# A change to a kernel

A Trainium2 kernel in raw Bass. Each change is traced through the code before it is run; then its result is given, and at the end why.

## The inputs

From the reference program:

~~~python
D_MODEL = 1024
BATCH = 1
SEQ = 512
DEPTH = 2
CHUNK = 64
Q_BLOCK = 128
DIFF_HEADS = 4
DIFF_QK_DIM = 64
DIFF_V_DIM = 2 * DIFF_QK_DIM
DIFF_QK_WIDTH = DIFF_HEADS * 2 * DIFF_QK_DIM
DIFF_WIDTH = DIFF_HEADS * DIFF_V_DIM
SSM_WIDTH = D_MODEL - DIFF_WIDTH
SSM_GROUP = 16
SSM_GROUPS = SSM_WIDTH // SSM_GROUP
SSM_STATE = 64
EVEN_IN = 2 * DIFF_QK_WIDTH + DIFF_WIDTH + SSM_WIDTH
FOX_HEAD_DIM = 64
FOX_HEADS = D_MODEL // FOX_HEAD_DIM
FOX_IN = 3 * D_MODEL + FOX_HEADS
D_FF = 4 * D_MODEL
ROPE_THETA = 10000.0
LN_EPS = 1e-5
RMS_EPS = 1e-6
DEEPNORM_ALPHA = (2 * DEPTH) ** 0.25
DEEPNORM_BETA = (8 * DEPTH) ** -0.25
N_EVEN = (DEPTH + 1) // 2
N_ODD = DEPTH // 2
kernel_name = "hybrid_diffattn_s5_fox_deepnorm"
~~~

The reference program's inputs, by name, type and shape:

~~~text
x: float32 [1, 512, 1024]
ab_w_in: float32 [1, 1024, 2048]
ab_lambda: float32 [1, 4, 64]
ab_subln_g: float32 [1, 4, 128]
ssm_a_re: float32 [1, 32, 64]
ssm_a_im: float32 [1, 32, 64]
ssm_log_dt: float32 [1, 32]
ssm_b_re: float32 [1, 32, 64, 16]
ssm_b_im: float32 [1, 32, 64, 16]
ssm_c_re: float32 [1, 32, 16, 64]
ssm_c_im: float32 [1, 32, 16, 64]
ssm_d: float32 [1, 512]
ssm_glu_w: float32 [1, 512, 512]
ssm_glu_b: float32 [1, 512]
ab_w_out: float32 [1, 1024, 1024]
fox_w_in: float32 [1, 1024, 3088]
fox_b_f: float32 [1, 16]
fox_w_out: float32 [1, 1024, 1024]
ln1_g: float32 [2, 1024]
ln1_b: float32 [2, 1024]
ffn_w1: float32 [2, 1024, 4096]
ffn_w2: float32 [2, 4096, 1024]
ln2_g: float32 [2, 1024]
ln2_b: float32 [2, 1024]
~~~

## The kernel

This version passes the check below. Parts that the changes do not touch are left out, as marked.

~~~python
import math
from contextlib import ExitStack
import numpy as np
import concourse.bass as bass
from concourse import mybir
F32 = mybir.dt.float32
F32R = mybir.dt.float32r
BF16 = mybir.dt.bfloat16
I32 = mybir.dt.int32
ALU = mybir.AluOpType
ACT = mybir.ActivationFunctionType
AX = mybir.AxisListType
P = 128
D = 1024
S = 512
KB = D // P
TT = S // P
D_FF = 4 * D
SLAB_K = 4
COLS = 512
HEADS_STAGE = 8
DH = 64
ALPHA = 4.0 ** 0.25
LN_EPS = 1e-5
# ... lines 25 to 28 left out
GCH = 16
NSTATE = 64
L = 8
NCH = S // L
# ... lines 33 to 42 stand in the diff
G_U, G_Q, G_K, G_V, G_GLU, G_OUT0, G_MLP0, G_L1, G_OUT1, G_MLP1 = 0, 1, 2, 3, 4, 5, 7, 31, 37, 39
def event_table():
    order = [(g, 2 * g + kh, kh) for g in (G_U, G_Q, G_K, G_V) for kh in range(2)]
# ... lines 46 to 54 left out
    for g, n, ends in order:
# ... lines 56 to 63 left out
EVAC_DVE_LN = [8, 72, 80, 144]
CHUNK_EVENTS = 13
def wait(eng, sem, value, r=0, per=0):
# ... lines 67 to 71 left out
def trunk(nc, t):
    with ExitStack() as ctx:
        def sb(name, shape, dt=F32):
            return ctx.enter_context(nc.sbuf_tensor(name, shape, dt))
        def sem(name):
            return ctx.enter_context(nc.semaphore(name))
# ... lines 78 to 82 left out
        slab_hi = sb("slab_hi", [P, 2, SLAB_K, COLS], F32R)
        slab_lo = sb("slab_lo", [P, 2, SLAB_K, COLS], F32R)
        act_f32 = float32_over("act_f32", 2 * KB * S)
        act_hi = sb("act_hi", [P, KB, S], F32R)
        act_lo = sb("act_lo", [P, KB, S], F32R)
# ... lines 88 to 92 left out
        const = sb("const", [P, C_MASK0])
        consth = sb("consth", [P, 3, P], BF16)
        sgn = sb("sgn", [P, 1])
        small = sb("small", [P, S_N])
        stats = sb("stats", [P, TT, 12])
        mv = sb("mv", [P, TT, 2])
        lns = sb("lns", [P, 5, TT])
        gw_hi = sb("gw_hi", [P, KB, 16], F32R)
        gw_lo = sb("gw_lo", [P, KB, 16], F32R)
        arena = sb("arena", [P, 17920])
        def view(off, *shape):
            n = int(np.prod(shape))
            assert off + n <= 17920
            v = arena[:, off:off + n]
            if len(shape) == 2:
                return v.rearrange("p (a b) -> p a b", a=shape[0])
            if len(shape) == 3:
                return v.rearrange("p (a b c) -> p a b c", a=shape[0], b=shape[1])
            return v
# ... lines 112 to 118 stand in the diff
        e_buf = view(8192, 4, S)
        pt_buf = view(10240, 2, S)
        q_slot = view(11264, 2, S)
        o_stage = view(12288, TT, P)
# ... lines 123 to 125 left out
        z_rec = view(13344, 16)
        coef = view(13360, 16)
        lam = view(13376, 8)
        rms = view(13384, 5, TT)
# ... lines 130 to 138 stand in the diff
        rot_c = view(10240, 2, S)
        consth_f = view(12288, 2, P)
        v_nat = acc[:, 0:2, :].rearrange("p a (b n) -> p (a b) n", n=COLS)
        tmp_a = view(8192, 2, S)
        tmp_b = view(9216, 2, S)
        banks = [ctx.enter_context(nc.psum_tensor(f"bank{i}", [P, 512], F32)) for i in range(8)]
        def norm_bank(k):
            return banks[(k + 4) % 8]
        def bank_set(g):
            return banks[4 * (g % 2):4 * (g % 2) + 4]
# ... lines 149 to 151 left out
        pe_event = sem("pe_event")
# ... lines 153 to 159 left out
        act_ready = sem("act_ready")
        relu_done = sem("relu_done")
        hid_hi_done = sem("hid_hi_done")
        sq_done = sem("sq_done")
        hid_ready = sem("hid_ready")
        dve_step = sem("dve_step")
# ... lines 166 to 172 stand in the diff
        ln_split = sem("ln_split")
        row_in = sem("row_in")
        acc_init = sem("acc_init")
# ... lines 176 to 179 left out
        at_q, at_s, at_m, at_e, at_p, at_t, at_c, at_v, at_z, at_o, at_sq, at_n, at_x = (
            sem("at_" + n) for n in ("q", "s", "m", "e", "p", "t", "c", "v", "z", "o", "sq", "n", "x"))
        at_ns = sem("at_ns")
# ... lines 183 to 190 stand in the diff
        fx_q, fx_s, fx_m, fx_e, fx_t, fx_c, fx_v, fx_o, fx_x, fx_h = (sem("fx_" + n) for n in "qsmetcvoxh")
        xt = acc[:, :, :].rearrange("p a (b n) -> p (a b) n", n=S)
        u_t = view(13824, 4, S)
        b_ri, b_ir = view(15872, GROUPS, GCH), view(16384, GROUPS, GCH)
        c_ri, c_ir = view(16896, GROUPS, GCH), view(17408, GROUPS, GCH)
        HG = GROUPS // 2
# ... lines 197 to 238 left out
        def slab_source(n):
            if n < SL_OUT0:
                col = {SL_U: 3, SL_Q: 0, SL_K: 1, SL_V: 2}[n - n % 2]
                return w_src(t["ab_w_in"], n % 2, col * COLS)
            if n == SL_GLU:
                return w_src(t["ssm_glu_w"], 0, 0)
            if n < SL_MLP0:
                kh, h = ((n - SL_OUT0) // 2, 0) if n < SL_OUT0 + 3 else (n - SL_OUT0 - 3, 1)
                return w_src(t["ab_w_out"], kh, h * COLS)
            if n < SL_OUT1:
                j = n - SL_L1
                half, part, kh = j // 6, (j % 6) // 2, j % 2
                return w_src(t["fox_w_in"], kh, part * D + half * COLS)
            j = n - SL_OUT1
            return w_src(t["fox_w_out"], j % 2, (j // 2) * COLS)
# ... lines 254 to 280 left out
        def _(sp):
            def slab(n, src, r=0, per=0):
                wait(sp, slab_hi_ready, n - 1, r, per)
                wait(sp, slab_lo_ready, n - 1, r, per)
                sp.dma_start(slab_raw[:, n % 2, :, :], src).then_inc(slab_landed[n % 2], 16)
# ... lines 286 to 296 left out
            sp.dma_start(small[:, :], t["small"]).then_inc(ssm_in, 16)
            sp.dma_start(sgn[:, :], t["const"][:, C_SGN:C_SGN + 1], allow_slow_non_contiguous=True).then_inc(ssm_in, 16)
# ... lines 299 to 301 left out
            sp.dma_start(const[:, :], t["const"][:, 0:C_MASK0]).then_inc(const_in, 16)
            sp.dma_start(view(15872, 4, GROUPS * GCH), t["ssm_bc"]).then_inc(bc_in, 16)
            slab(2, slab_source(2))
            slab(3, slab_source(3))
            sp.dma_start(consth_f, t["const"][:, C_MASK0:C_CC]).then_inc(const_in, 16)
            sp.dma_start(rot_c[:, :, :], t["const"][:, C_CC:C_SGN].rearrange("p (a n) -> p a n", a=2)).then_inc(rope_in, 16)
            sp.dma_start(sub_g[:, :], t["ab_subln_g"].rearrange("a h v -> a (h v)").broadcast_to([P, S])).then_inc(subg_in, 16)
            sp.dma_start(lam_in[:, :, :], t["ab_lambda"].broadcast_to([P, 4, DH])).then_inc(lam_dma, 16)
# ... lines 310 to 316 left out
            slab(SL_L1, slab_source(SL_L1))
            slab(SL_L1 + 1, slab_source(SL_L1 + 1))
            sp.dma_start(gate_w[:, :, :], t["fox_w_in"].rearrange("(k p) n -> p k n", p=P)[:, :, 3 * D:3 * D + 16]).then_inc(gate_in, 16)
            def decay_rows(half):
# ... lines 321 to 330 stand in the diff
            for n in range(SL_L1 + 8, SL_MLP1):
                slab(n, slab_source(n))
            with sp.Fori(0, 3) as r:
                mlp_slabs(1, SL_MLP1, r)
# ... lines 335 to 340 left out
        def _(pe):
            mm = nc.tensor.matmul
            def three(out, a_hi, a_lo, b_hi, b_lo, first, last):
                mm(out, a_hi, b_hi, start=first, stop=False)
                mm(out, a_hi, b_lo, start=False, stop=False)
                return mm(out, a_lo, b_hi, start=False, stop=last)
            def slab_wait(n, r=0):
                wait(pe, slab_hi_ready, n + 1, r, 8)
                wait(pe, slab_lo_ready, n + 1, r, 8)
            def weights_left(g, n, kh, nk, r=0, a=None, out_set=None):
                slab_wait(n, r)
                a_hi, a_lo = a or (act_hi, act_lo)
                for c in range(4):
                    for k in range(SLAB_K):
                        cs = slice(c * P, (c + 1) * P)
                        ins = three(bank_set(g)[c][:, :], slab_hi[:, n % 2, k, cs], slab_lo[:, n % 2, k, cs],
                                    a_hi[:, kh * SLAB_K + k, :], a_lo[:, kh * SLAB_K + k, :],
                                    kh == 0 and k == 0, kh == nk - 1 and k == SLAB_K - 1)
                    if kh == nk - 1:
# ... lines 360 to 365 stand in the diff
                for tt in range(TT):
                    for k in range(SLAB_K):
                        ts = slice(tt * P, (tt + 1) * P)
                        ins = three(bank_set(g)[tt][:, :], a_hi[:, base + k, ts], a_lo[:, base + k, ts],
                                    slab_hi[:, n % 2, k, :], slab_lo[:, n % 2, k, :],
                                    kh == 0 and k == 0, kh == nk - 1 and k == SLAB_K - 1)
                    if kh == nk - 1:
                        ins.then_inc(pe_event, 1)
                if kh < nk - 1:
                    ins.then_inc(pe_event, 1)
            def swap_rotary(g, j):
                for c in range(4):
                    pe.wait_ge(rot_copied, 4 * j + c + 1)
                    mm(bank_set(g)[c][:, :], swap32, rot_x[:, c, :], start=True, stop=True).then_inc(rot_swapped, 1)
            act = (act_hi, act_lo)
            for kh in range(2):
                pe.wait_ge(act_ready, 4 * kh + 4)
# ... lines 383 to 390 left out
            for q in range(8):
# ... lines 392 to 397 left out
                for g in range(4):
                    src = f_half[q // 4][:, ((q % 4) * 4 + g) * P:((q % 4) * 4 + g + 1) * P]
                    ins = nc.tensor.transpose(bank_set(G_Q)[q % 4][:, g * P:(g + 1) * P], src, ident)
                ins.then_inc(ss_tr, 1)
# ... lines 402 to 409 left out
            def diff_head(r, first, last):
                def S_(i):
# ... lines 412 to 414 left out
                    for m in range(2):
                        ks = k_all[0:DH, bass.ds(r * 2 + (2 * (i // TT) + m), 1), 0:n].rearrange("p a n -> p (a n)")
                        ins = scores(banks[2 * (i % 2) + m], q_slot[0:DH, m, n - P:n], ks, i % TT, 0)
                    ins.then_inc(at_s, 1)
                def T_(i):
                    wait(pe, at_p, i + 1, r, 4)
                    wait(pe, at_c, i - 1, r, 4)
                    for j in range(i + 1):
                        ins = nc.tensor.transpose(banks[4 + i % 2][:, j * P:(j + 1) * P],
                                                  e_buf[:, 2 * (i % 2), j * P:(j + 1) * P], ident)
                    ins.then_inc(at_t, 1)
                def V_(i):
                    wait(pe, at_c, i + 1, r, 4)
                    wait(pe, at_o, i, r, 4)
                    for j in range(i % TT + 1):
                        vs = v_nat[:, j, bass.ds(r * P + (i // TT) * P, P)]
                        ins = mm(banks[6][:, 0:P], pt_buf[:, i % 2, j * P:(j + 1) * P], vs,
                                 start=(j == 0), stop=(j == i % TT))
                    ins.then_inc(at_v, 1)
                def X_(k):
                    wait(pe, at_n, TT * (k + 1), r, TT)
                    wait(pe, act_ready, 8 + k, r, 1)
                    for i in range(TT):
                        ins = nc.tensor.transpose(banks[7][:, i * P:(i + 1) * P], o_stage[:, i, :], ident)
# ... lines 439 to 454 left out
            def impulse_responses():
                pe.wait_ge(at_e, 32)
                for q in range(8):
# ... lines 458 to 461 left out
                    for g in range(4):
                        rhs = ca_half[q // 4][:, ((q % 4) * 4 + g) * P:((q % 4) * 4 + g + 1) * P]
                        ins = mm(banks[q % 4][0:GCH, g * P:(g + 1) * P], bb1[:, 4 * q + g, :], rhs, start=True, stop=True)
# ... lines 465 to 484 left out
            for b in range(NB):
                for g in range(b * GB, (b + 1) * GB):
                    col = (g - b * GB) * NCH
                    lhs = f_half[g // HG][:, (g % HG) * P:(g % HG + 1) * P]
                    ins = mm(banks[b][:, col:col + NCH], lhs, u8[:, g, :], start=True, stop=True)
                ins.then_inc(ss_s, 1)
# ... lines 491 to 494 left out
            for b in range(NB):
# ... lines 496 to 500 left out
                for g in range(b * GB, (b + 1) * GB):
# ... lines 502 to 504 left out
                    ins = mm(out, ca_half[g // HG][:, (g % HG) * P:(g % HG + 1) * P], x_buf[:, g, :],
                             start=False, stop=True)
                ins.then_inc(ss_y, 1)
# ... lines 508 to 511 left out
            pe.wait_ge(act_ready, 16)
# ... lines 513 to 515 left out
            def norm_transposes(l):
                pe.wait_ge(evac_dve, EVAC_DVE_LN[l] - 4)
                for i in range(TT):
                    pe.wait_ge(xhat_ready, 4 * l + i + 1)
                    for k in range(KB):
                        if i == 0 and k >= 4:
                            pe.wait_ge(evac_dve, EVAC_DVE_LN[l] + k - 7)
                        ins = nc.tensor.transpose(norm_bank(k)[:, i * P:(i + 1) * P],
                                                  resid[:, i, k * P:(k + 1) * P], ident)
                        if i == TT - 1:
                            ins.then_inc(ln_psum, 1)
            def mlp(g0, n0, r, d0, h0, ready):
                for c in range(2):
                    g, n, rr = g0 + 3 * c, n0 + 4 * c, r
# ... lines 530 to 537 stand in the diff
                    for half in range(2):
                        if half:
                            wait(pe, relu_done, h0 + 4 * c + 4, rr, 8)
                            slab_wait(n + 3, rr)
                        for k in range(SLAB_K):
                            if half == 0:
                                wait(pe, hid_ready, h0 + 4 * c + k + 1, rr, 8)
                            for tt in range(TT):
                                ts = slice(tt * P, (tt + 1) * P)
                                ins = three(bank_set(g + 1 + half)[tt][:, :], hid_hi[:, k, ts], hid_lo[:, k, ts],
                                            slab_hi[:, (n + 2 + half) % 2, k, :], slab_lo[:, (n + 2 + half) % 2, k, :],
                                            k == 0, k == SLAB_K - 1)
# ... lines 550 to 558 stand in the diff
                def S_(j):
                    hh, i = j // TT, j % TT
                    wait(pe, fx_q, 8 * half + hh + 1, r, 2)
                    wait(pe, fx_e, u0 + j - 3, r, 8)
                    ks = k_all[0:DH + 2, bass.ds(r * 2 + hh, 1), 0:P * (i + 1)].rearrange("p a n -> p (a n)")
                    scores(banks[j % 4], q_slot[0:DH + 2, hh % 2, i * P:(i + 1) * P], ks, i, 1).then_inc(fx_s, 1)
                def T_(j):
                    wait(pe, fx_e, u0 + j + 1, r, 8)
                    wait(pe, fx_c, u0 + j - 1, r, 8)
                    for b in range(j % TT + 1):
                        ins = nc.tensor.transpose(banks[4 + j % 2][:, b * P:(b + 1) * P],
                                                  e_buf[:, j % 4, b * P:(b + 1) * P], ident)
                    ins.then_inc(fx_t, 1)
                def V_(j):
                    wait(pe, fx_c, u0 + j + 1, r, 8)
                    wait(pe, fx_o, u0 + j, r, 8)
                    for b in range(j % TT + 1):
                        vs = v_nat[:, b, bass.ds(r * P + (j // TT) * DH, DH)]
                        ins = mm(banks[6][:, 0:DH], pt_buf[:, j % 2, b * P:(b + 1) * P], vs,
                                 start=(b == 0), stop=(b == j % TT))
                    ins.then_inc(fx_v, 1)
                def X_(k):
                    wait(pe, fx_o, u0 + 8 * (k + 1), r, 8)
                    wait(pe, act_ready, 32 + 4 * half + k, r, 1)
                    for i in range(TT):
                        ins = nc.tensor.transpose(banks[7][:, i * P:(i + 1) * P], o_stage[:, i, :], ident)
                    ins.then_inc(fx_x, 1)
# ... lines 586 to 596 left out
                if last:
                    V_(7)
                    X_(0)
# ... lines 600 to 625 stand in the diff
                weights_right(g0 + 2, n0 + 4, 0, 2, act, 0)
                weights_right(g0 + 2, n0 + 5, 1, 2, act, SLAB_K)
                pe.wait_ge(evac_act, 4 + 4 * half + 4)
# ... lines 629 to 632 left out
                fox_pair_pe(half, 3, False, True)
            pe.wait_ge(act_ready, 40)
            for h in range(2):
# ... lines 636 to 644 stand in the diff
            def step(self, ins):
                self.count += 1
                ins.then_inc(self.sem, 1)
            def settle(self):
                wait(self.eng, self.sem, self.count, self.r, self.per)
            def pipelined(self, n, per_body, body):
                body(0, True, False)
                start = self.count
                with self.eng.Fori(1, n - 1) as r:
                    self.count, self.r, self.per = start - per_body, r, per_body
                    body(r, False, False)
                    assert self.count == start, self.count - start
                self.count, self.r, self.per = start + (n - 2) * per_body, 0, 0
                body(n - 1, False, True)
        @block.vector
        def _(dve):
            st = Steps(dve, dve_step)
            tt_, ts_, stt = nc.vector.tensor_tensor, nc.vector.tensor_scalar, nc.vector.scalar_tensor_tensor
            def split(n, r=0):
                wait(dve, slab_hi_ready, n + 1, r, 8)
                tt_(slab_lo[:, n % 2, :, :], slab_raw[:, n % 2, :, :], slab_hi[:, n % 2, :, :].bitcast(F32),
                    ALU.subtract).then_inc(slab_lo_ready, 1)
# ... lines 667 to 669 left out
            def do(ins):
                st.step(ins)
                st.settle()
# ... lines 673 to 769 left out
            for kb in range(2):
                ks = slice(4 * kb, 4 * kb + 4)
                dve.wait_ge(stem_hi, kb + 1)
                tt_(act_lo[:, ks, :], xt[:, ks, :], act_hi[:, ks, :].bitcast(F32), ALU.subtract).then_inc(act_ready, 4)
# ... lines 774 to 806 left out
            rotary(G_Q, 0, q_all)
            split(6)
            split(7)
# ... lines 810 to 817 stand in the diff
                st.step(stt(tmp, tmp, -0.5, x, ALU.mult, ALU.mult))
                st.settle()
                return stt(out, tmp, 1.5, y, ALU.add, ALU.mult)
            def diff_head(r, first, last):
# ... lines 822 to 837 left out
                def C_(i):
# ... lines 839 to 841 left out
                    nc.vector.tensor_copy(pt_buf[:, i % 2, 0:n], banks[4 + i % 2][:, 0:n]).then_inc(at_c, 1)
# ... lines 843 to 858 left out
                def L_(k):
                    wait(dve, at_ns, k + 1, r, 1)
                    tt_(act_lo[:, bass.ds(r + k, 1), :], banks[7][:, :].unsqueeze(1),
                        act_hi[:, bass.ds(r + k, 1), :].bitcast(F32), ALU.subtract).then_inc(act_ready, 1)
# ... lines 863 to 866 left out
                for i in range(TT):
# ... lines 868 to 876 left out
                    if i == 3 and not first:
                        L_(-1)
                if last:
# ... lines 880 to 886 stand in the diff
                    dve.wait_ge(ss_scan, b)
                dve.wait_ge(ss_sw, b + 1)
                st.step(tt_(work1, s_buf[:, bs, :], e_cos[:, bs, :], ALU.mult))
                st.step(tt_(work2, banks[4 + b][:, :].rearrange("p (g c) -> p g c", g=GB), e_sin[:, bs, :], ALU.mult))
# ... lines 891 to 895 left out
            def entering_states(b):
# ... lines 897 to 905 left out
                tt_(x_buf[:, bs, 1:NCH], work3[:, :, 0:n], work4[:, :, 0:n], ALU.subtract).then_inc(ss_x, 1)
# ... lines 907 to 924 left out
            for b in range(4):
                dve.wait_ge(glu_hi, b + 1)
                tt_(hid_lo[:, b, :], y_t[:, b, :], hid_hi[:, b, :].bitcast(F32), ALU.subtract).then_inc(glu_rhs, 1)
            for b in range(4):
# ... lines 929 to 934 left out
                tt_(act_lo[:, 4 + b, :], tmp_b[:, b % 2, :], act_hi[:, 4 + b, :].bitcast(F32), ALU.subtract).then_inc(act_ready, 1)
            def evac_and_norm(l, evac):
                for i in range(TT):
                    evac(i)
                    dve.wait_ge(evac_dve, EVAC_DVE_LN[l] - TT + i + 1)
                    for h in range(2):
# ... lines 941 to 954 stand in the diff
                stt(acc[:, i, cs], resid[:, i, cs], ALPHA, bank_set(g)[i][:, :], ALU.mult, ALU.add).then_inc(evac_dve, 1)
            def out_projection(l, g0, n0):
                split(n0 + 2)
# ... lines 958 to 965 stand in the diff
            out_projection(0, G_OUT0, SL_OUT0 + 1)
            def norm_split(l):
                for k in range(KB):
# ... lines 969 to 971 left out
                    tt_(act_lo[:, k, :], tmp_a[:, k % 2, :], act_hi[:, k, :].bitcast(F32), ALU.subtract).then_inc(act_ready, 1)
            def mlp(g0, n0, h0, r, norm=None):
                for c in range(2):
                    g, n = g0 + 3 * c, n0 + 4 * c
                    split(n + 2, r)
                    for k in range(4):
                        wait(dve, relu_done, h0 + 4 * c + k + 1, r, 8)
                        tt_(tmp_b[:, k % 2, :], tmp_a[:, k % 2, :], tmp_a[:, k % 2, :], ALU.mult).then_inc(sq_done, 1)
                        wait(dve, sq_done, h0 + 4 * c + k + 1, r, 8)
                        wait(dve, hid_hi_done, h0 + 4 * c + k + 1, r, 8)
                        tt_(hid_lo[:, k, :], tmp_b[:, k % 2, :], hid_hi[:, k, :].bitcast(F32),
                            ALU.subtract).then_inc(hid_ready, 1)
# ... lines 984 to 990 stand in the diff
                        def evac(i):
                            wait(dve, pe_event, BANK_EVENT[g + 1 + half, i], r, 2 * CHUNK_EVENTS)
                            cs = slice(half * COLS, (half + 1) * COLS)
                            tt_(acc[:, i, cs], acc[:, i, cs], bank_set(g + 1 + half)[i][:, :], ALU.add).then_inc(evac_dve, 1)
# ... lines 995 to 1000 stand in the diff
                                evac(i)
            norm_split(0)
            mlp(G_MLP0, SL_MLP0, 0, 0)
            with dve.Fori(1, 3) as r:
                mlp(G_MLP0, SL_MLP0, 0, r)
            mlp(G_MLP0, SL_MLP0, 0, 3, norm=1)
# ... lines 1007 to 1021 stand in the diff
                    wait(dve, fx_s, u0 + j + 1, r, 8)
                    nc.vector.tensor_reduce(neg_max[:, j % 8:j % 8 + 1], banks[j % 4][:, 0:P * (j % TT + 1)],
                                            AX.X, ALU.max, negate=True).then_inc(fx_m, 1)
                def C_(j):
# ... lines 1026 to 1028 left out
                    nc.vector.tensor_copy(pt_buf[:, j % 2, 0:n], banks[4 + j % 2][:, 0:n]).then_inc(fx_c, 1)
                def O_(j):
# ... lines 1031 to 1034 left out
                    cs = slice((j // TT) % 2 * DH, ((j // TT) % 2 + 1) * DH)
                    ts_(o_stage[:, j % TT, cs], banks[6][:, 0:DH], z_rec[:, j % 8:j % 8 + 1], None,
                        ALU.mult).then_inc(fx_o, 1)
                def L_(k):
                    wait(dve, fx_h, 4 * half + k + 1, r, 1)
                    hi, lo, b0 = (hid_hi, hid_lo, 0) if half == 0 else (act_hi, act_lo, 4)
                    tt_(lo[:, bass.ds(r + (k + b0), 1), :], banks[7][:, :].unsqueeze(1),
                        hi[:, bass.ds(r + (k + b0), 1), :].bitcast(F32), ALU.subtract).then_inc(act_ready, 1)
# ... lines 1043 to 1045 left out
                for j in range(8):
# ... lines 1047 to 1052 left out
                    if j == 3 and not first:
                        L_(-1)
                if last:
                    O_(7)
# ... lines 1057 to 1063 stand in the diff
                    dve.wait_ge(pe_event, BANK_EVENT[g0 + 1, c])
                    st.step(nc.vector.tensor_copy(k_all[0:DH, 2 * c, :], bank_set(g0 + 1)[c][0:DH, :]))
                    nc.vector.tensor_copy(k_all[0:DH, 2 * c + 1, :], bank_set(g0 + 1)[c][DH:P, :]).then_inc(evac_k1, 1)
# ... lines 1067 to 1084 left out
        def _(sc):
            act = nc.scalar.activation
            def split(n, r=0):
                if isinstance(r, int):
                    sc.wait_ge(slab_landed[n % 2], 16 * ((n + 8 * r) // 2 + 1))
                else:
                    wait(sc, slab_landed[n % 2], 16 * (n // 2 + 1), r, 64)
                if n >= 2:
                    wait(sc, pe_event, SLAB_EVENT[n - 2], r, 2 * CHUNK_EVENTS)
                act(slab_hi[:, n % 2, :, :], slab_raw[:, n % 2, :, :], ACT.Copy).then_inc(slab_hi_ready, 1)
            for kb in range(2):
                ks = slice(4 * kb, 4 * kb + 4)
                sc.wait_ge(xt_in[kb], 16)
                act(act_hi[:, ks, :], xt[:, ks, :], ACT.Copy).then_inc(stem_hi, 1)
# ... lines 1099 to 1131 left out
            def diff_head(r, first, last):
                def E_(i):
                    n = P * (i % TT + 1)
                    for m in range(2):
# ... lines 1136 to 1138 left out
                        act(e_buf[:, 2 * (i % 2) + m, 0:n], banks[2 * (i % 2) + m][:, 0:n], ACT.Exp,
                            bias=neg_max[:, col:col + 1], accum_out=z_sum[:, col:col + 1]).then_inc(at_e, 1)
# ... lines 1141 to 1185 left out
            for b in range(4):
                sc.wait_ge(pe_event, BANK_EVENT[G_GLU, b])
                if b > 1:
                    sc.wait_ge(glu_full, b - 1)
                act(tmp_a[:, b % 2, :], bank_set(G_GLU)[b][:, :], ACT.Sigmoid,
                    bias=small[:, S_GLUB + b:S_GLUB + b + 1]).then_inc(glu_sig, 1)
                sc.wait_ge(glu_full, b + 1)
                act(act_hi[:, 4 + b, :], tmp_b[:, b % 2, :], ACT.Copy).then_inc(glu_act, 1)
# ... lines 1194 to 1200 stand in the diff
            def norm_hi(l):
                for k in range(KB):
                    sc.wait_ge(ln_psum, 8 * l + k + 1)
                    act(act_hi[:, k, :], norm_bank(k)[:, :], ACT.Identity,
                        scale=small[:, S_LNG + 8 * l + k:S_LNG + 8 * l + k + 1],
                        bias=small[:, S_LNB + 8 * l + k:S_LNB + 8 * l + k + 1]).then_inc(act_hi_done, 1)
            def mlp(g0, n0, h0, r, norm=None):
                for c in range(2):
                    g, n = g0 + 3 * c, n0 + 4 * c
                    split(n + 2, r)
                    for k in range(4):
                        m = h0 + 4 * c + k + 1
                        wait(sc, pe_event, BANK_EVENT[g, k], r, 2 * CHUNK_EVENTS)
                        wait(sc, sq_done, m - 2, r, 8)
                        wait(sc, hid_hi_done, m - 2, r, 8)
                        act(tmp_a[:, k % 2, :], bank_set(g)[k][:, :], ACT.Relu).then_inc(relu_done, 1)
                        wait(sc, relu_done, m, r, 8)
                        act(hid_hi[:, k, :], tmp_a[:, k % 2, :], ACT.Square).then_inc(hid_hi_done, 1)
                    split(n + 3, r)
                    ends = norm is not None and c == 1
                    if norm != 3 or not ends:
                        split(n + 4, r)
                    if ends:
                        normalise(norm, 0)
                    if norm != 3 or not ends:
                        split(n + 5, r)
                    if ends:
                        normalise(norm, 1)
# ... lines 1229 to 1233 left out
            with sc.Fori(1, 3) as r:
                mlp(G_MLP0, SL_MLP0, 0, r)
            mlp(G_MLP0, SL_MLP0, 0, 3, norm=1)
# ... lines 1237 to 1246 stand in the diff
                    wait(sc, fx_x, 4 * half + k + 1, r, 1)
                    hi, b0 = (hid_hi, 0) if half == 0 else (act_hi, 4)
                    act(hi[:, bass.ds(r + (k + b0), 1), :], banks[7][:, :].unsqueeze(1), ACT.Copy).then_inc(fx_h, 1)
                for j in range(8):
# ... lines 1251 to 1255 left out
                    if j == 4 and not first:
                        H_(-1)
                if last:
# ... lines 1259 to 1265 stand in the diff
                    act(q_all[0:DH, 2 * c + 1, :], bank_set(g0)[c][DH:P, :], ACT.Copy, scale=DH ** -0.5).then_inc(evac_q1, 1)
                split(n0 + 3)
                split(n0 + 4)
                split(n0 + 5)
                split(n0 + 6)
                for i in range(TT):
                    sc.wait_ge(pe_event, BANK_EVENT[g0 + 2, i])
                    act(v_nat[:, i, :], bank_set(g0 + 2)[i][:, :], ACT.Copy).then_inc(evac_act, 1)
# ... lines 1274 to 1289 left out
        def _(pool):
# ... lines 1291 to 1331 left out
            pool.wait_ge(act_ready, 8)
# ... lines 1333 to 1339 left out
            pool.wait_ge(pe_event, SLAB_EVENT[SL_V + 1])
# ... lines 1341 to 1353 left out
            def rows_in(l):
                st.settle()
                for j, name in enumerate(("g", "b")):
# ... lines 1357 to 1366 stand in the diff
                    st.settle()
                    nc.gpsimd.tensor_tensor(acc[:, i, :], acc[:, i, :], ln_row[:, 1, :], ALU.add).then_inc(acc_init, 1)
            pool.wait_ge(act_ready, 16)
# ... lines 1370 to 1375 stand in the diff
                st.settle()
                nc.gpsimd.tensor_tensor(resid[:, i, :], resid[:, i, :], ln_row[:, 1, :], ALU.add).then_inc(resid_ready, 1)
# ... lines 1378 to 1384 left out
                with pool.Fori(1, 4) as r:
                    q_slots(fx_q, fx_s, 8, DH + 2, (32 * half - 4, 32 * half), r)
# ... lines 1387 to 1392 stand in the diff
                st.settle()
                nc.gpsimd.tensor_tensor(acc[:, i, :], acc[:, i, :], ln_row[:, 1, :], ALU.add).then_inc(out_ready_pool, 1)
ROPE_THETA = 10000.0
def constants():
    c = np.zeros((P, C_N), np.float32)
    i = np.arange(P)
# ... lines 1399 to 1405 stand in the diff
    ang = np.arange(S, dtype=np.float32)[:, None] * inv[None, :]
    cos, sin = np.cos(ang).T.astype(np.float32), np.sin(ang).T.astype(np.float32)
    c[:, C_CC:C_CC + S] = np.tile(cos, (4, 1))
# ... lines 1409 to 1411 left out
def kernel(**inputs):
# ... lines 1413 to 1420 left out
    def per_state(v):
        return _np.concatenate([v.T, v.T])
    ln_g = _np.stack([a["ln1_g"], a["ln2_g"]], 1)
    ln_b = _np.stack([a["ln1_b"], a["ln2_b"]], 1)
# ... lines 1425 to 1431 stand in the diff
    arrays = {
        "x": a["x"], "xt": a["x"][0].T.reshape(KB, P, S).transpose(1, 0, 2), "const": constants(), "small": small,
# ... lines 1434 to 1448 left out
~~~

## The check

Each version is built for the chip and then run in the instruction-level simulator with its race detector on. The run must end, and the outputs must be finite and agree with the reference within bounds. A version can fail by a data race, a semaphore race, a deadlock, NaN or inf, wrong values, a read of memory that it has not written, or a refusal by the build. The simulator fills memory that was never written with NaN and refuses most reads of bytes that still belong to an earlier tile. The race detector takes semaphore waits and drains, with what follows from them, as order. Queue order serves between TensorE's matmuls and transposes, except in the row-tile case below; on another engine it does not order a compute instruction's write after an earlier compute instruction's read, whatever the distance. It also counts as data races, when nothing orders them, two engines on one PSUM bank and 32-partition quadrant, reads included; two matmuls from different row tiles of one tiling mode into one bank and quadrant; and two Pool instructions in which different Q7 cores both read or both write the same 16 partitions, the cores being counted from each operand's start partition. A wait on an engine's compute instruction covers its earlier compute instructions. Most reads of SBUF or PSUM bytes last written under another tensor's name are refused, padding included.

## Change 1, to the kernel above

~~~diff
--- before.py
+++ after.py
@@ -33,10 +33,10 @@
 GB = 8
 NB = GROUPS // GB
 KD = 2 * L - 1
-C_ID, C_SW64, C_SW32, C_TRI, C_MASK0, C_MASK1, C_CC, C_SS, C_SGN = 0, 128, 256, 384, 896, 1024, 1152, 1664, 2176
-C_N = 2177
+C_ID, C_SW64, C_SW32, C_MASK0, C_MASK1, C_CC, C_SS, C_SGN = 0, 128, 256, 384, 512, 640, 1152, 1664
+C_N = 1665
 S_LNG, S_LNB, S_ARE, S_AIM, S_LDT, S_D, S_GLUB, S_BF = 0, 32, 64, 96, 128, 160, 164, 168
-S_N = 184
+S_N = 169
 SL_U, SL_Q, SL_K, SL_V, SL_OUT0, SL_GLU, SL_MLP0 = 0, 2, 4, 6, 8, 9, 13
 SL_L1 = 45
 SL_OUT1, SL_MLP1, SL_END = 57, 61, 93
@@ -112,7 +112,6 @@
         ident = const[:, C_ID:C_ID + P]
         swap64 = const[:, C_SW64:C_SW64 + P]
         swap32 = const[:, C_SW32:C_SW32 + P]
-        tri = const[:, C_TRI:C_TRI + S]
         ident_h, mask_h = consth[:, 0, :], [consth[:, 1, :], consth[:, 2, :]]
         q_all = view(0, 8, S)
         k_all = view(4096, 8, S)
@@ -130,9 +129,10 @@
         lam_in = view(13440, 4, DH)
         lam_pr = view(13696, 2, DH)
         sq_scr = sb("sq_scr", [P, P])
-        logf = view(13824, 4, TT, 16)
-        fcum = view(14080, 2, S)
-        gate_w = view(15104, KB, 16)
+        logf = view(10240, 2, S)
+        fcum = view(14208, 2, S)
+        ones = view(12288, S)
+        gate_w = view(13824, KB, 16)
         ln_row = view(15232, 2, D)
         rot_x = acc[:, 2:4, :].rearrange("p a (b n) -> p (a b) n", n=S)
         rot_t = view(8192, 2, S)
@@ -166,7 +166,7 @@
         act_step = sem("act_step")
         pool_step = sem("pool_step")
         ln_var = sem("ln_var")
-        ln_rstd = sem("ln_rstd")
+        ln_rstd = [sem("ln_rstd_pool"), sem("ln_rstd_dve")]
         xhat_ready = sem("xhat_ready")
         ln_psum = sem("ln_psum")
         ln_full = sem("ln_full")
@@ -183,8 +183,8 @@
         lam_dma, lam_sum, lam_exp, lam_done, subg_in = (
             sem("lam_dma"), sem("lam_sum"), sem("lam_exp"), sem("lam_done"), sem("subg_in"))
         rope_in = sem("rope_in")
-        gate_in, gate_mm, gate_z, gate_log, gate_cum, gate_row = (
-            sem("gate_in"), sem("gate_mm"), sem("gate_z"), sem("gate_log"), sem("gate_cum"), sem("gate_row"))
+        gate_in, gate_mm, gate_z, gate_cum = (
+            sem("gate_in"), sem("gate_mm"), sem("gate_z"), sem("gate_cum"))
         decay_in, ones_set = sem("decay_in"), sem("ones_set")
         gate_w_split, gate_w_hi = sem("gate_w_split"), sem("gate_w_hi")
         evac_q1, evac_k1 = sem("evac_q1"), sem("evac_k1")
@@ -321,10 +321,12 @@
                 hs = slice(8 * half, 8 * half + 8)
                 sp.dma_start(q_all[DH:DH + 1, :, :], fcum[hs, 0, :]).then_inc(decay_in, 16)
                 sp.dma_start(k_all[DH + 1:DH + 2, :, :], fcum[hs, 1, :]).then_inc(decay_in, 16)
+            slab(SL_L1 + 2, slab_source(SL_L1 + 2))
+            slab(SL_L1 + 3, slab_source(SL_L1 + 3))
             sp.wait_ge(ones_set, 2)
             sp.wait_ge(gate_cum, 2)
             decay_rows(0)
-            for n in range(SL_L1 + 2, SL_L1 + 8):
+            for n in range(SL_L1 + 4, SL_L1 + 8):
                 slab(n, slab_source(n))
             sp.wait_ge(fx_s, 32)
             decay_rows(1)
@@ -360,6 +362,15 @@
                         ins.then_inc(pe_event, 1)
                 if kh < nk - 1:
                     ins.then_inc(pe_event, 1)
+            def weights_left_first(g, n, base):
+                slab_wait(n)
+                for j in range(SLAB_K):
+                    pe.wait_ge(act_ready, base + j + 1)
+                    for c, k in [(c, j) for c in range(j)] + [(j, k) for k in range(j + 1)]:
+                        cs = slice(c * P, (c + 1) * P)
+                        ins = three(bank_set(g)[c][:, :], slab_hi[:, n % 2, k, cs], slab_lo[:, n % 2, k, cs],
+                                    act_hi[:, k, :], act_lo[:, k, :], k == 0, False)
+                ins.then_inc(pe_event, 1)
             def weights_right(g, n, kh, nk, a, base, r=0):
                 slab_wait(n, r)
                 a_hi, a_lo = a
@@ -530,8 +541,12 @@
                     dv = d0 + 8 * c
                     wait(pe, evac_dve, dv - 4, rr, 16)
                     for kh in range(2):
-                        if isinstance(r, int) and r == 0 and c == 0:
-                            pe.wait_ge(act_ready, ready + 4 * kh)
+                        first = isinstance(r, int) and r == 0 and c == 0
+                        if first and kh == 0:
+                            weights_left_first(g, n, ready)
+                            continue
+                        if first:
+                            pe.wait_ge(act_ready, ready + KB)
                         weights_left(g, n + kh, kh, 2, rr)
                     wait(pe, evac_dve, dv, rr, 16)
                     slab_wait(n + 2, rr)
@@ -550,9 +565,9 @@
                                 if k == SLAB_K - 1:
                                     ins.then_inc(pe_event, 1)
             norm_transposes(0)
-            mlp(G_MLP0, SL_MLP0, 0, 8, 0, 20)
+            mlp(G_MLP0, SL_MLP0, 0, 8, 0, 16)
             with pe.Fori(1, 4) as r:
-                mlp(G_MLP0, SL_MLP0, r, 8, 0, 20)
+                mlp(G_MLP0, SL_MLP0, r, 8, 0, 16)
             norm_transposes(1)
             def fox_pair_pe(half, r, first, last):
                 u0 = 32 * half
@@ -600,26 +615,22 @@
             def decay_gate():
                 pe.wait_ge(gate_in, 16)
                 pe.wait_ge(gate_w_split, 2)
-                pe.wait_ge(act_ready, 32)
-                for i in range(TT):
-                    ts = slice(i * P, (i + 1) * P)
-                    for k in range(KB):
-                        ins = three(banks[0][:, i * 16:(i + 1) * 16], act_hi[:, k, ts], act_lo[:, k, ts],
-                                    gw_hi[:, k, :], gw_lo[:, k, :], k == 0, k == KB - 1)
+                for k in range(KB):
+                    ins = three(banks[0][0:16, :], gw_hi[:, k, :], gw_lo[:, k, :],
+                                act_hi[:, k, :], act_lo[:, k, :], k == 0, k == KB - 1)
                 ins.then_inc(gate_mm, 1)
-                pe.wait_ge(gate_log, 1)
-                for i in range(TT):
-                    ins = mm(banks[1][0:16, i * P:S], logf[:, 3, i, :], tri[:, 0:S - i * P],
-                             start=(i == 0), stop=(i == TT - 1), skip_group_check=True)
-                ins.then_inc(gate_mm, 1)
-                pe.wait_ge(gate_cum, 2)
-            decay_gate()
             for half in range(2):
                 n0, g0 = SL_L1 + 6 * half, G_L1 + 3 * half
                 if half:
                     pe.wait_ge(act_ready, 36)
-                weights_left(g0, n0, 0, 2)
+                    weights_left(g0, n0, 0, 2)
+                else:
+                    weights_left_first(g0, n0, 24)
+                    pe.wait_ge(act_ready, 32)
+                    decay_gate()
                 weights_left(g0, n0 + 1, 1, 2)
+                if half == 0:
+                    pe.wait_ge(gate_z, 1)
                 weights_left(g0 + 1, n0 + 2, 0, 2)
                 weights_left(g0 + 1, n0 + 3, 1, 2)
                 pe.wait_ge(evac_q1, 4 * half + 4)
@@ -636,9 +647,9 @@
                 weights_right(G_OUT1 + h, SL_OUT1 + 2 * h, 0, 2, (hid_hi, hid_lo), 0)
                 weights_right(G_OUT1 + h, SL_OUT1 + 2 * h + 1, 1, 2, act, SLAB_K)
             norm_transposes(2)
-            mlp(G_MLP1, SL_MLP1, 0, EVAC_DVE_LN[2], 32, 44)
+            mlp(G_MLP1, SL_MLP1, 0, EVAC_DVE_LN[2], 32, 40)
             with pe.Fori(1, 4) as r:
-                mlp(G_MLP1, SL_MLP1, r, EVAC_DVE_LN[2], 32, 44)
+                mlp(G_MLP1, SL_MLP1, r, EVAC_DVE_LN[2], 32, 40)
         class Steps:
             def __init__(self, eng, sem_):
                 self.eng, self.sem, self.count, self.r, self.per = eng, sem_, 0, 0, 0
@@ -810,8 +821,7 @@
             rotary(G_K, 1, k_all)
             split(8)
             def rsqrt_seed(y, x):
-                do(ts_(y.bitcast(I32), x.bitcast(I32), 1, None, ALU.logical_shift_right))
-                do(ts_(y.bitcast(I32), y.bitcast(I32), -1.0, float(0x5F3759DF), ALU.mult, ALU.add))
+                do(ts_(y.bitcast(I32), x.bitcast(I32), -0.5, float(0x5F3759DF), ALU.mult, ALU.add))
             def rsqrt_newton(y, x, tmp, out):
                 st.step(tt_(tmp, y, y, ALU.mult))
                 st.settle()
@@ -880,7 +890,7 @@
                     O_(TT - 1)
                     N_(0)
                     L_(0)
-            st.pipelined(4, 4 * 2 + 12, diff_head)
+            st.pipelined(4, 4 * 2 + 11, diff_head)
             def chunk_inputs(b):
                 bs = slice(b * GB, (b + 1) * GB)
                 if b:
@@ -941,14 +951,14 @@
                         st.step(nc.vector.bn_stats(stats[:, i, 6 * h:6 * h + 6], acc[:, i, h * 512:(h + 1) * 512]))
                     st.settle()
                     nc.vector.bn_aggr(mv[:, i, :], stats[:, i, :]).then_inc(ln_var, 1)
-                    if i % 2:
+                    if i == TT - 1:
                         s2 = slice(i - 1, i + 1)
                         dve.wait_ge(ln_var, 4 * l + i + 1)
                         do(ts_(lns[:, 2, s2], mv[:, s2, 1], LN_EPS, None, ALU.add))
                         rsqrt_seed(lns[:, 4, s2], lns[:, 2, s2])
                         for _ in range(3):
                             do(rsqrt_newton(lns[:, 4, s2], lns[:, 2, s2], lns[:, 3, s2], lns[:, 4, s2]))
-                        stt(lns[:, 1, s2], mv[:, s2, 0], -1.0, lns[:, 4, s2], ALU.mult, ALU.mult).then_inc(ln_rstd, 1)
+                        stt(lns[:, 1, s2], mv[:, s2, 0], -1.0, lns[:, 4, s2], ALU.mult, ALU.mult).then_inc(ln_rstd[1], 1)
             def evac_out(g, h, i):
                 dve.wait_ge(pe_event, BANK_EVENT[g, i])
                 cs = slice(h * COLS, (h + 1) * COLS)
@@ -958,8 +968,8 @@
                 for i in range(TT):
                     evac_out(g0, 0, i)
                 split(n0 + 3)
+                evac_and_norm(l, lambda i: evac_out(g0 + 1, 1, i))
                 split(n0 + 4)
-                evac_and_norm(l, lambda i: evac_out(g0 + 1, 1, i))
                 split(n0 + 5)
             split(SL_OUT0 + 2)
             dve.wait_ge(x_in, 16)
@@ -984,7 +994,7 @@
                     split(n + 3, r)
                     for half in range(2):
                         ends = norm is not None and c == 1
-                        if not ends or (norm == 1 and half == 0):
+                        if not ends:
                             split(n + 4 + half, r)
                         if isinstance(r, int) and r == 0 and c == 0 and half == 0:
                             dve.wait_ge(acc_init, 4 + h0 // 8)
@@ -995,6 +1005,7 @@
                         if ends and half == 1:
                             evac_and_norm(norm, evac)
                             if norm == 1:
+                                split(n + 4, r)
                                 split(n + 5, r)
                         else:
                             for i in range(TT):
@@ -1007,15 +1018,17 @@
             norm_split(1)
             dve.wait_ge(gate_w_hi, 1)
             tt_(gw_lo[:, :, :], gate_w[:, :, :], gw_hi[:, :, :].bitcast(F32), ALU.subtract).then_inc(gate_w_split, 2)
+            st.step(nc.vector.memset(ones[0:16, :], 1.0))
+            split(SL_L1 + 2)
+            z, zl = logf[0:16, 0, :], logf[0:16, 1, :]
             dve.wait_ge(gate_mm, 1)
-            bf = small[:, S_BF:S_BF + 16].unsqueeze(1).broadcast_to([P, TT, 16])
-            do(tt_(logf[:, 0, :, :], banks[0][:, 0:64].rearrange("p (a h) -> p a h", a=TT), bf, ALU.add))
-            stt(logf[:, 1, :, :], logf[:, 0, :, :], -1.0, logf[:, 0, :, :], ALU.mult, ALU.max).then_inc(gate_z, 1)
+            do(ts_(z, banks[0][0:16, :], small[0:16, S_BF:S_BF + 1], None, ALU.add))
+            stt(zl, z, -1.0, z, ALU.mult, ALU.max).then_inc(gate_z, 1)
             dve.wait_ge(gate_z, 3)
-            stt(logf[:, 3, :, :], logf[:, 0, :, :], 0.0, logf[:, 2, :, :], ALU.min, ALU.subtract).then_inc(gate_log, 1)
-            dve.wait_ge(gate_mm, 2)
-            nc.vector.tensor_copy(fcum[0:16, 0, :], banks[1][0:16, :]).then_inc(gate_cum, 1)
-            ts_(fcum[0:16, 1, :], banks[1][0:16, :], -1.0, None, ALU.mult).then_inc(gate_cum, 1)
+            do(stt(z, z, 0.0, zl, ALU.min, ALU.subtract))
+            nc.vector.tensor_tensor_scan(fcum[0:16, 0, :], ones[0:16, :], z, 0.0, ALU.mult, ALU.add).then_inc(gate_cum, 1)
+            dve.wait_ge(gate_cum, 1)
+            ts_(fcum[0:16, 1, :], fcum[0:16, 0, :], -1.0, None, ALU.mult).then_inc(gate_cum, 1)
             def fox_pair(half, r, first, last):
                 u0 = 32 * half
                 def M_(j):
@@ -1057,7 +1070,8 @@
                     L_(0)
             for half in range(2):
                 n0, g0 = SL_L1 + 6 * half, G_L1 + 3 * half
-                split(n0 + 2)
+                if half:
+                    split(n0 + 2)
                 split(n0 + 3)
                 split(n0 + 4)
                 for c in range(4):
@@ -1194,7 +1208,7 @@
             for n in range(SL_OUT0 + 2, SL_MLP0 + 1):
                 split(n)
             def normalise(l, pair):
-                sc.wait_ge(ln_rstd, 2 * l + pair + 1)
+                sc.wait_ge(ln_rstd[pair], l + 1)
                 for i in (2 * pair, 2 * pair + 1):
                     act(resid[:, i, :], acc[:, i, :], ACT.Identity, scale=lns[:, 4, i:i + 1],
                         bias=lns[:, 1, i:i + 1]).then_inc(xhat_ready, 1)
@@ -1237,10 +1251,12 @@
             norm_hi(1)
             sc.wait_ge(gate_in, 16)
             act(gw_hi[:, :, :], gate_w[:, :, :], ACT.Copy).then_inc(gate_w_hi, 1)
+            split(SL_L1 + 2)
+            zl = logf[0:16, 1, :]
             sc.wait_ge(gate_z, 1)
-            act(logf[:, 2, :, :], logf[:, 1, :, :], ACT.Exp, scale=-1.0).then_inc(gate_z, 1)
+            act(zl, zl, ACT.Exp, scale=-1.0).then_inc(gate_z, 1)
             sc.wait_ge(gate_z, 2)
-            act(logf[:, 2, :, :], logf[:, 2, :, :], ACT.Ln, bias=1.0).then_inc(gate_z, 1)
+            act(zl, zl, ACT.Ln, bias=1.0).then_inc(gate_z, 1)
             def fox_pair(half, r, first, last):
                 u0 = 32 * half
                 def H_(k):
@@ -1259,7 +1275,8 @@
                     H_(0)
             for half in range(2):
                 n0, g0 = SL_L1 + 6 * half, G_L1 + 3 * half
-                split(n0 + 2)
+                if half:
+                    split(n0 + 2)
                 for c in range(4):
                     sc.wait_ge(pe_event, BANK_EVENT[g0, c])
                     act(q_all[0:DH, 2 * c, :], bank_set(g0)[c][0:DH, :], ACT.Copy, scale=DH ** -0.5).then_inc(act_step, 1)
@@ -1357,10 +1374,28 @@
                     row = t["ln%d_%s" % (1 + l % 2, name)][l // 2:l // 2 + 1, :].broadcast_to([P, D])
                     pool.dma_start(ln_row[:, j, :], row).then_inc(row_in, 16)
                 pool.wait_ge(row_in, 32 * (l + 1))
+            def rstd(l):
+                ts_, tt_ = nc.gpsimd.tensor_scalar, nc.gpsimd.tensor_tensor
+                def do(ins):
+                    st.step(ins)
+                    st.settle()
+                s2 = slice(0, 2)
+                x, y, w = lns[:, 2, s2], lns[:, 4, s2], lns[:, 3, s2]
+                pool.wait_ge(ln_var, 4 * l + 2)
+                do(ts_(x, mv[:, s2, 1], LN_EPS, None, ALU.add))
+                do(ts_(y.bitcast(I32), x.bitcast(I32), -0.5, float(0x5F3759DF), ALU.mult, ALU.add))
+                for _ in range(3):
+                    do(tt_(w, y, y, ALU.mult))
+                    do(tt_(w, w, x, ALU.mult))
+                    do(ts_(w, w, -0.5, 1.5, ALU.mult, ALU.add))
+                    do(tt_(y, y, w, ALU.mult))
+                do(tt_(w, mv[:, s2, 0], y, ALU.mult))
+                ts_(lns[:, 1, s2], w, -1.0, None, ALU.mult).then_inc(ln_rstd[0], 1)
             def scaled_residual(l):
                 rows_in(l)
                 st.step(nc.gpsimd.tensor_scalar(ln_row[:, :, :], ln_row[:, :, :], ALPHA, None, ALU.mult))
                 st.settle()
+                rstd(l)
                 for i in range(TT):
                     pool.wait_ge(xhat_ready, 4 * l + i + 1)
                     st.step(nc.gpsimd.tensor_tensor(acc[:, i, :], resid[:, i, :], ln_row[:, 0, :], ALU.mult))
@@ -1370,6 +1405,7 @@
             scaled_residual(0)
             pool.wait_ge(acc_init, 4)
             rows_in(1)
+            rstd(1)
             pool.wait_ge(ln_psum, 16)
             for i in range(TT):
                 st.step(nc.gpsimd.tensor_tensor(resid[:, i, :], resid[:, i, :], ln_row[:, 0, :], ALU.mult))
@@ -1387,6 +1423,7 @@
             scaled_residual(2)
             pool.wait_ge(acc_init, 8)
             rows_in(3)
+            rstd(3)
             for i in range(2):
                 pool.wait_ge(xhat_ready, 12 + i + 1)
                 st.step(nc.gpsimd.tensor_tensor(acc[:, i, :], resid[:, i, :], ln_row[:, 0, :], ALU.mult))
@@ -1399,7 +1436,6 @@
     c[i, C_ID + i] = 1
     c[i, C_SW64 + (i + 64) % P] = np.where(i < 64, -1, 1)
     c[i, C_SW32 + (i ^ 32)] = 1
-    c[:, C_TRI:C_TRI + S] = np.arange(S)[None, :] >= i[:, None]
     c[:, C_MASK0:C_MASK0 + P] = np.where((i[None, :] // DH) > (i[:, None] // DH), NEG, 0)
     c[:, C_MASK1:C_MASK1 + P] = np.where(i[None, :] > i[:, None], NEG, 0)
     inv = (np.float32(ROPE_THETA) ** (-np.arange(0, DH, 2, dtype=np.float32) / np.float32(DH))).astype(np.float32)
@@ -1425,7 +1461,7 @@
     small = _np.concatenate([
         cols(ln_g), cols(ln_b), per_state(a["ssm_a_re"][0]), per_state(a["ssm_a_im"][0]),
         _np.broadcast_to(a["ssm_log_dt"][0], (P, GROUPS)), cols(a["ssm_d"][0]), cols(a["ssm_glu_b"][0]),
-        _np.broadcast_to(a["fox_b_f"][0], (P, 16))], axis=1)
+        _np.pad(a["fox_b_f"][0], (0, P - 16))[:, None]], axis=1)
     b_re, b_im = (a[n][0].transpose(1, 0, 2).reshape(NSTATE, -1) for n in ("ssm_b_re", "ssm_b_im"))
     c_re, c_im = (a[n][0].transpose(2, 0, 1).reshape(NSTATE, -1) for n in ("ssm_c_re", "ssm_c_im"))
     ssm_bc = _np.stack([_np.concatenate(p) for p in ((b_re, b_im), (b_im, b_re), (c_re, c_im), (c_im, c_re))], 1)
~~~

### Trace

1. The hunks in order.
 - Constants: `tri` goes; offsets become 0, 128, 256, 384, 512, 640, 1152, 1664; `S_N` is 169.
 - Views: `logf` 10240–11264, `ones` 12288–12800, `gate_w` 13824–13952, `fcum` 14208–15232.
 - Semaphores: `ln_rstd` becomes a pair; `gate_log` and `gate_row` go.
 - SP: slabs 47 and 48 are issued before the `gate_cum` wait.
 - PE: `weights_left_first`; `mlp` bases 16 and 40; `decay_gate` writes `banks[0][0:16, :]`; a `gate_z` wait is added, and the `gate_log` and `gate_cum` waits go.
 - DVE: one-instruction seed, `pipelined` 8+11, statistics only for token tiles 2–3, moved splits, gate by scan.
 - ACT: `normalise` waits on `ln_rstd[pair]`; split 47 moves; `Exp` and `Ln` run in place.
 - Pool: `rstd(l)` for tiles 0–1.
 - Host: no `tri` fill; `fox_b_f` padded into one column.

2. Constants. `const` takes columns 0:384, enough for the three matrices. `consth_f` takes 384:640, 256 columns into `view(12288, 2, P)`. `rot_c` takes 640:1664, 1024 columns. `sgn` takes column 1664 of 1665. `small` is 4·32+32+4+4+1 = 169 wide, and the pad gives `[128, 1]`. Every printed use of `tri` is removed.

3. `ones` shares bytes with `o_stage`, and `logf` with `pt_buf`. All are views of `arena`, so the name stays one. Could the fox `C_` or `O_` write over a pending read? `C_` writes `pt_buf` on DVE after `dve.wait_ge(gate_z, 3)`, which covers ACT's last access to `zl`; the `do(stt(...))` settles DVE's own read of it. The scan's reads of `ones` and `z` are covered by `dve.wait_ge(gate_cum, 1)`, ahead of any `O_` or `C_`. The memset of `ones` is a `st.step`, and the following `do` settles the whole count before the scan reads it.

4. `gate_w` and `fcum` now lie in the old `u_t` bytes (13824–15872), whose users belong to the SSM phase. The `gate_w` DMA follows `slab(SL_L1 + 1)`, which needs `slab_lo_ready` 45, deep in the first MLP. `fcum` ends at 15232, where `ln_row` starts. `decay_rows(1)` reads `fcum` late, and no printed fox buffer reaches it: `gate_w` ends at 13952 and the rest lie lower.

5. `weights_left_first`. For j=0 it issues (0,0); j=1: (0,1),(1,0),(1,1); j=3: (0,3),(1,3),(2,3),(3,0..3). That is 1+3+5+7 = 16 pairs, with k=0 first in each bank, so the starting flag clears each bank once before anything is added. Does a bank get overwritten while ACT or DVE still reads a transposed block? Groups 7, 31 and 39 are odd: banks 4–7, which are `norm_bank(0..3)`. Bank 4+c is first written at j=c after `act_ready` base+c+1, given by the split of block c, which follows ACT's read. Other banks still being read are separate banks.

6. The `act_ready` counts: 8 stem, 4 diff heads, 4 GLU make 16; `norm_split(0)` 24; `norm_split(1)` 32; fox 40; `norm_split(2)` 48. Bases 16, 24 and 40 agree, and `ready + KB` gives 24 and 48. The one `pe_event` increment equals that of `weights_left` with kh=0, so `SLAB_EVENT` and `BANK_EVENT` keep their meaning.

7. The gate on PE. `banks[0]` is `norm_bank(4)`; `act_ready` 32 closes its reads. The product is `gw.T @ act`, K=128, 16 output partitions, 512 columns, one full bank. The next writer is `weights_left(g0 + 1, ...)`, g0+1=32, banks 0–3. DVE's only read of bank 0 is settled by `do(ts_(z, ...))` before the increment behind `pe.wait_ge(gate_z, 1)`. `banks[1]` is no longer used here, so the dropped `gate_cum` wait guards nothing on PE in PSUM. The wait for the decay rows is among the lines left out.

8. Gate values: z plus bias by partition; `zl` = |z|; exp(−|z|); ln(1+·); min(z,0) minus that; the scan gives 1·state + z, an inclusive prefix as `tri` did. Two SBUF inputs both start at partition 0, so the Trainium skill's quadrant warning on the Vector engine does not bite. `gate_z` steps 1 (DVE), 2, 3 (ACT), each after a wait on the previous value.

9. Is there a cycle around slab 47? SP issues it once slab 45 is split. ACT's split 47 needs `SLAB_EVENT[45]`, the end of `weights_left_first`, which needs `act_ready` 28 and splits through 45; `norm_hi(1)` and `norm_split(1)` precede the new splits on both engines. DVE's split 47 follows, then `gate_mm`, which PE reaches without slab 47. Slab 48 needs only slab 46 split. SP then waits on `gate_cum` 2, which DVE reaches without slab 49. No loop appears.

10. Moved splits. At the end of MLP0, r=3, c=1: n+3 = 44 is split before the normalisation, 45 and 46 after. ACT's split 45 needs slab 43 low-split for its DMA and split 46 needs 44; both precede. In `out_projection`, 11 and 12 still precede the evacuation; 13 and 14 are needed only by the MLP. ACT's exact place for split 14 is left out; its printed needs are not DVE's split 13.

11. Pool `rstd`. It touches `lns[..., 0:2]` and `mv[:, 0:2]`; DVE works on 2:4. `ln_var` 4l+2 covers the two `bn_aggr` writes. Each dependent operation is settled, answering the skill's GPSIMD caution about consecutive Pool instructions; all operands start at partition 0. Reuse in l+1 is reached only through ACT's normalise and DVE's next `ln_var`. `normalise(l, 0)` waits for l+1 and Pool signals once for each of l = 0, 1, 2, 3; DVE likewise for pair 1. Each `semaphore` has one incrementing engine.

12. Can Pool be late and block itself? `rstd(0)` waits before any `xhat_ready` wait; `rstd(1)` comes after `acc_init` 4, which DVE's accumulation needs; `rstd(3)` after `acc_init` 8. Order holds.

13. The seed: −0.5·bits + 0x5F3759DF in fp32 is off by at most some hundreds of integer units, which three Newton steps absorb. Pool computes y(1.5−0.5xy²), then −mean·y, the same formula. The seed loses one step, so 12 becomes 11 if `N_`, left out, calls it once; the 12 to 11 change fits one call.

14. Weighing. No fault was followed to a failure. The riskiest new access is the reuse of `pt_buf` and `o_stage` bytes for the gate, closed by `dve.wait_ge(gate_z, 3)` and `dve.wait_ge(gate_cum, 1)`. Residual doubt lies in the Pool's int32 `tensor_scalar` and in omitted lines. The forecast is a pass.

Verdict before the run: it passes the check (chance of passing: 80 in 100).

### Result

The version passed the check.

## Why change 1 passed

A near version deadlocked:

~~~text
DeadlockException: Deadlock detected!
simulate(): machine quiescent with 17 timeline(s) still parked — deadlock:
  core 0 I-269: parked on SemWait { wait: SyncWait { sync_type: semaphore, id: 164, ant_name: Some("gate_cum"), wait_mode: sem_ge_imm, wait_value: Some(2), wait_reg: None }, receive_overhead_ns: 0 }
  core 0 I-2726: parked on SemWait { wait: SyncWait { sync_type: semaphore, id: 163, ant_name: Some("gate_z"), wait_mode: sem_ge_imm, wait_value: Some(1), wait_reg: None }, receive_overhead_ns: 12 }
[cut]
~~~

From that version to this one:

~~~diff
--- before.py
+++ after.py
@@ -322,8 +322,10 @@
                 sp.dma_start(q_all[DH:DH + 1, :, :], fcum[hs, 0, :]).then_inc(decay_in, 16)
                 sp.dma_start(k_all[DH + 1:DH + 2, :, :], fcum[hs, 1, :]).then_inc(decay_in, 16)
+            slab(SL_L1 + 2, slab_source(SL_L1 + 2))
+            slab(SL_L1 + 3, slab_source(SL_L1 + 3))
             sp.wait_ge(ones_set, 2)
             sp.wait_ge(gate_cum, 2)
             decay_rows(0)
-            for n in range(SL_L1 + 2, SL_L1 + 8):
+            for n in range(SL_L1 + 4, SL_L1 + 8):
                 slab(n, slab_source(n))
             sp.wait_ge(fx_s, 32)
~~~

The easiest place to break was the order between slab `SL_L1 + 2` (45+2 = 47) and the gate. The change puts `split(SL_L1 + 2)` ahead of the gate on both DVE and ACT. DVE reaches `dve.wait_ge(gate_mm, 1)`, and later the two `gate_cum` increments, only after `slab_hi_ready` 48. ACT gives that only after `slab_landed[1]` shows slab 47's DMA.

In the near version SP issued slab 47 after `sp.wait_ge(gate_cum, 2)`. That closes a loop: SP waits on DVE, DVE on ACT, ACT on SP's DMA. The message fits. I-269, parked on `gate_cum` 2, is likely SP. I-2726, parked on `gate_z` 1, is likely PE at `pe.wait_ge(gate_z, 1)`, a victim of the stalled DVE. The DVE and ACT waits are not in the printed part.

This version's `slab(SL_L1 + 2, slab_source(SL_L1 + 2))` stands before that wait. Its own waits are `slab_hi_ready` and `slab_lo_ready` 46, that is slabs 0 to 45 split; slab 48's are 47, slabs 0 to 46. Both are met without the gate. The rule comes from the code: each queue runs its waits in program order.

The trace in hindsight. The forecast was right. Step 9 decided it: it followed SP, ACT, DVE and PE around slab 47 and found that slabs 47 and 48 need only slabs 45 and 46 split. One phrase of step 1 is false: "statistics only for token tiles 2–3". DVE still runs `bn_stats` and `bn_aggr` for all four tiles, as step 11 assumes; only the reciprocal deviation and `lns[:, 1, s2]` are limited to tiles 2–3. Step 14 ranked the `pt_buf` and `o_stage` reuse as the riskiest access, while the near version broke at the slab order of step 9. Steps 7, 10 and 13 rest partly on left-out lines: the decay-row wait, ACT's split 14, and how often `N_` calls the seed. The pass settles those doubts, and the Pool int32 `tensor_scalar`, for this build and simulator; a run on a chip is not run.

To carry over. When a slab's split is moved ahead of a computation on the consuming engines, check that the queue issuing that slab's DMA does so before its own wait on the computation's result.
